# A change to a kernel

A Trainium2 kernel in Tile. Each change is traced through the code before it is run; then its result is given, and at the end why.

## The inputs

From the reference program:

~~~python
D_MODEL = 2048
BATCH = 1
SEQ = 256
DEPTH = 1
HEAD_DIM = 128
ATTN_HEADS = 8
ATTN_KV_HEADS = 2
ATTN_GROUP = ATTN_HEADS // ATTN_KV_HEADS
WINDOW = 128
ATTN_BLOCK = 128
N_BUCKETS = 32
MAX_DISTANCE = 128
DN_HEADS = 8
DN_KEY_DIM = 128
DN_VAL_DIM = 128
CONV_WIDTH = 5
DN_CHUNK = 64
MIX_WIDTH = ATTN_HEADS * HEAD_DIM + DN_HEADS * DN_VAL_DIM
PEER_HEADS = 8
PEER_NKEYS = 128
PEER_EXPERTS = PEER_NKEYS * PEER_NKEYS
PEER_QDIM = 256
PEER_HALF = PEER_QDIM // 2
PEER_TOPK = 16
PEER_BLOCK = 128
DEEPNORM_ALPHA = (2.0 * DEPTH) ** 0.25
DEEPNORM_BETA = (8.0 * DEPTH) ** -0.25
LN_EPS = 1e-5
RMS_EPS = 1e-6
SPLIT_SIZES = (ATTN_HEADS * HEAD_DIM, ATTN_KV_HEADS * HEAD_DIM, ATTN_KV_HEADS * HEAD_DIM,
               DN_HEADS * DN_KEY_DIM, DN_HEADS * DN_KEY_DIM, DN_HEADS * DN_VAL_DIM, DN_HEADS * DN_VAL_DIM,
               2 * DN_HEADS, 2 * DN_HEADS)
IN_WIDTH = int(sum(SPLIT_SIZES))
SPLIT_POINTS = tuple(int(c) for c in np.cumsum(SPLIT_SIZES)[:-1])
def setup_inputs(seed: int = 0) -> dict:
    key = jax.random.key(seed)
    ks = jax.random.split(key, 17)
    f32 = jnp.float32
    nrm = lambda k, shape, scale: jax.random.normal(k, shape, f32) * scale
    x = nrm(ks[0], (BATCH, SEQ, D_MODEL), 1.0)
    w_in = nrm(ks[1], (DEPTH, D_MODEL, IN_WIDTH), D_MODEL ** -0.5)
    conv_w = nrm(ks[2], (DEPTH, CONV_WIDTH, CONV_CH), CONV_WIDTH ** -0.5)
    a_log = jnp.log(jax.random.uniform(ks[3], (DEPTH, 2, DN_HEADS), f32, 1.0, 16.0))
    dt = jnp.exp(jax.random.uniform(ks[4], (DEPTH, 2, DN_HEADS), f32, math.log(1e-3), math.log(1e-1)))
    dt_bias = dt + jnp.log(-jnp.expm1(-dt))
    dn_norm_w = 1.0 + nrm(ks[5], (DEPTH, DN_VAL_DIM), 0.02)
    attn_sink = nrm(ks[6], (DEPTH, ATTN_HEADS), 0.5)
    rel_bias = nrm(ks[7], (N_BUCKETS, ATTN_HEADS), 0.5)
    w_out = nrm(ks[8], (DEPTH, MIX_WIDTH, D_MODEL), MIX_WIDTH ** -0.5 * DEEPNORM_BETA)
    ln1_g = 1.0 + nrm(ks[9], (DEPTH, D_MODEL), 0.02)
    ln1_b = nrm(ks[10], (DEPTH, D_MODEL), 0.02)
    peer_wq = nrm(ks[11], (DEPTH, D_MODEL, PEER_HEADS * PEER_QDIM), D_MODEL ** -0.5)
    peer_keys = nrm(ks[12], (DEPTH, 2, PEER_NKEYS, PEER_HALF), PEER_HALF ** -0.5)
    peer_u = nrm(ks[13], (DEPTH, PEER_EXPERTS, D_MODEL), D_MODEL ** -0.5)
    peer_v = nrm(ks[14], (DEPTH, PEER_EXPERTS, D_MODEL), DEEPNORM_BETA * PEER_HEADS ** -0.5)
    ln2_g = 1.0 + nrm(ks[15], (DEPTH, D_MODEL), 0.02)
    ln2_b = nrm(ks[16], (DEPTH, D_MODEL), 0.02)
    return {"x": x, "w_in": w_in, "conv_w": conv_w, "a_log": a_log, "dt_bias": dt_bias,
            "dn_norm_w": dn_norm_w, "attn_sink": attn_sink, "rel_bias": rel_bias, "w_out": w_out,
            "ln1_g": ln1_g, "ln1_b": ln1_b, "peer_wq": peer_wq, "peer_keys": peer_keys,
            "peer_u": peer_u, "peer_v": peer_v, "ln2_g": ln2_g, "ln2_b": ln2_b}
def setup_inputs(seed=0):
    import zlib
    import numpy as np
    out = dict(_drawn_inputs(seed))
    spreads = {}
    factors = {'dn_norm_w': 7.108, 'attn_sink': 41.436, 'ln2_g': 7.541, 'ln2_b': 7.966, 'rel_bias': 4.424}
    for name, (base, spread) in spreads.items():
        noise = np.random.default_rng([zlib.crc32(name.encode()), seed]).standard_normal(out[name].shape)
        drawn = base * np.exp(spread * noise) if base else spread * noise
        out[name] = __import__('jax').numpy.asarray(drawn.astype(out[name].dtype))
    for name, factor in factors.items():
        out[name] = (out[name] * factor).astype(out[name].dtype)
    return out
~~~

## The kernel

This version passes the check below. Parts that the changes do not touch are left out, as marked.

~~~python
from collections import deque
from contextlib import ExitStack
import numpy as np
import concourse.bass as bass
from concourse import mybir
F32 = mybir.dt.float32
F32R = mybir.dt.float32r
BF16 = mybir.dt.bfloat16
F16 = mybir.dt.float16
U32 = mybir.dt.uint32
I32 = mybir.dt.int32
AF = mybir.ActivationFunctionType
ALU = mybir.AluOpType
AX = mybir.AxisListType
PSUM = bass.MemoryType.PSUM
DRAM = bass.MemoryType.DRAM
P = 128
T = 256
TB = 2
D = 2048
# ... lines 21 to 24 left out
ALPHA = 2.0 ** 0.25
# ... lines 26 to 30 left out
NJ = 128
JH = 64
AHEAD = 200
# ... lines 34 to 38 left out
WARM = 12
WARM1 = 10
UP = 2
DECAYS = {(1, 1): (2, 3), (2, 1): (3, 4), (3, 1): (4, 5), (3, 4): (5, 6), (4, 1): (6, 8)}
EXPS = {(2, 4): (2, 4), (4, 4): (4, 8)}
DEEP = 8
LATE = 4
# ... lines 46 to 53 stand in the diff
    nc = tc.nc
    show = dbg or (lambda *_: None)
    ctx = ExitStack()
    with ctx:
        base = ctx.enter_context(tc.tile_pool(name="base", bufs=1))
        stm = ctx.enter_context(tc.tile_pool(name="stm", bufs=2))
        sml = ctx.enter_context(tc.tile_pool(name="sml", bufs=2))
        psum = ctx.enter_context(tc.tile_pool(name="psum", bufs=4, space=PSUM))
        dram = ctx.enter_context(tc.tile_pool(name="dram", bufs=1, space=DRAM))
# ... lines 63 to 66 left out
        def fps():
            turn[1] += turn[0]
            return (gps, sps)[turn[1] % 2]()
        def cps():
            t = psum.tile([P, 512], F32, tag="c", name="cps", bufs=4)
            return t
        def sps():
            t = psum.tile([P, 512], F32, tag="s", name="sps", bufs=2)
            return t
        def row(src):
            return bass.AP(tensor=src.tensor, offset=src.offset, ap=[[0, P], [1, D]])
        share = [128]
        depth = [stm, 4]
        def stream(src, w=512, into=None):
            n = src.shape[1]
            raw = stm.tile([P, 1024], F32, tag="raw", name="raw", bufs=3)
            nc.sync.dma_start(raw[:, :n], src)
            parts = []
            for c in range(0, n, w):
# ... lines 86 to 90 left out
                m = w - share[0]
                with tc.high_priority(offset=AHEAD):
                    nc.scalar.activation(hi[:, :w], raw[:, c:c + w], AF.Copy)
                    nc.vector.tensor_sub(lo[:, :m], raw[:, c:c + m], hi[:, :m].bitcast(F32))
                    if m < w:
                        nc.gpsimd.tensor_sub(lo[:, m:w], raw[:, c + m:c + w], hi[:, m:w].bitcast(F32))
                parts.append((hi, lo))
            return parts
        def stationary(src):
            for half in range(2):
                parts = stream(src[half])
                for k in range(8):
                    hi, lo = parts[k // 4]
                    c = slice(k % 4 * P, k % 4 * P + P)
                    yield half * 8 + k, hi[:, c], lo[:, c]
        def block(src, m2):
            ps = fps()
            for kt, hi, lo in stationary(src):
# ... lines 109 to 117 left out
        def pieces(src, m2):
            ps = fps()
            for kt, hi, lo in stationary(src):
                for i, (w, s) in enumerate(((hi, 0), (hi, 1), (lo, 0))):
# ... lines 122 to 126 left out
        def narrow(src, m2):
            gen = pieces(src, m2)
            while True:
                try:
                    next(gen)
                except StopIteration as e:
                    return e.value
        def w_out_mms(acc, parts, p, first, last, tbs=(0, 1)):
            for c, (hi, lo) in enumerate(parts):
                for tb in tbs:
                    r = slice(tb * P, tb * P + P)
                    for j, (n, w) in enumerate(((0, hi), (0, lo), (1, hi))):
                        nc.tensor.matmul(acc[tb], mix2[:, p * 2 + c, n, r], w, start=first and c + j == 0,
                                         stop=last and c == 1 and j == 2)
        def w_out_quarter(q, acc):
            for p in ORDER:
                w_out_mms(acc, stream(a["w_out"][q, p]), p, p == ORDER[0], p == ORDER[-1])
                yield
        def gather(ps, out):
            tmp = uw.tile([P, T], F32, tag="tmp", name="tmp")
            nc.scalar.activation(tmp, ps[:, T:], AF.Copy)
            nc.vector.tensor_add(out, ps[:, :T], tmp)
        ident = base.tile([P, P], F32)
        nc.gpsimd.dma_start(ident, a["c_ident"])
        mhalf = base.tile([P, 4], F32)
        nc.vector.memset(mhalf, -0.5)
        def scales(st):
# ... lines 154 to 160 left out
            nc.vector.scalar_tensor_tensor(nb, mv[:, 0:1], -1.0, rs, op0=ALU.mult, op1=ALU.mult)
            return rs, nb, mv[:, 0:1]
        mpool = ctx.enter_context(tc.tile_pool(name="mpool", bufs=1))
        x2 = mpool.tile([P, KT, 2, T], F32R, tag="m2", name="x2")
        hnat_d = dram.tile([T, D], F32)
        fd = dram.tile([AH, 511], F32)
        fw_d = dram.tile([AH, P, 512], F32)
        lsc = dram.tile([DH, 4, 4, 32, 32], F32)
        xsc = dram.tile([DH, 4, 4, 32, 32], F32)
        V = nc.vector
        G = nc.gpsimd
        with tc.tile_pool(name="mixp", bufs=1) as mixp:
            mix2 = mixp.tile([P, KT, 2, T], F32R)
            with tc.tile_pool(name="fc", bufs=1) as fc, tc.tile_pool(name="fw", bufs=2) as fw:
# ... lines 175 to 177 left out
                def load_x(k, n):
                    raw = big("xr").rearrange("p (k u) t -> p k (u t)", u=2)[:, :n]
                    nc.sync.dma_start(raw, a["xT"][:, k * T:(k + n) * T].rearrange("p (k t) -> p k t", t=T))
                    return k, n, raw
                def split_x(k, n, raw):
                    nc.scalar.activation(x2[:, k:k + n, 0], raw, AF.Copy)
                    nc.vector.tensor_sub(x2[:, k:k + n, 1], raw, x2[:, k:k + n, 0].bitcast(F32))
                rest = fw.tile([P, 512], BF16, tag="c2", name="rest", bufs=5)
                V.memset(rest, 0.0)
                pw = cps()
                for _ in range(WARM):
# ... lines 189 to 191 left out
                pav = [gps() for _ in range(TB)]
                share[0] = 0
                xs = [load_x(*XP[0])]
                for m, (k0, n) in enumerate(WAV):
# ... lines 196 to 198 left out
                    if m + 1 < len(XP):
                        xs.append(load_x(*XP[m + 1]))
                    for k, (hi, lo) in enumerate(parts):
                        kt = k0 + k
                        c = slice(0, 288)
                        for tb in range(TB):
                            r = slice(tb * P, tb * P + P)
# ... lines 206 to 209 left out
                for tb in range(TB):
                    V.tensor_copy(ba[:, tb], pav[tb][:, 256:288])
                    nc.scalar.activation(avs[:, tb].rearrange("p g d -> p (g d)"), pav[tb][:, :256], AF.Copy)
                share[0] = 128
# ... lines 214 to 217 left out
                cut = np.cumsum([0, 16, 16, 2 * P, 120, 3 * P, 1, AH])
                part = [cst[:, i:j] for i, j in zip(cut[:-1], cut[1:])]
                dtb, nea, nw, sink = part[0], part[1], part[5], part[6]
                negm, lvl = (part[i].rearrange("p (n i) -> p n i", i=P) for i in (2, 4))
                tri = fw.tile([P, 2, P], F32, tag="c2", name="tri", bufs=5)
                nc.gpsimd.dma_start(tri, a["c_tri"])
                cw = part[3].rearrange("p (n i) -> p n i", i=5)
# ... lines 225 to 235 left out
                b16 = lambda t: t[:, None, :].to_broadcast([P, TB, 16])
# ... lines 237 to 243 left out
                V.scalar_tensor_tensor(y, z, -1.0, z, op0=ALU.mult, op1=ALU.max)
# ... lines 245 to 274 left out
                def decay(h):
# ... lines 276 to 280 left out
                    for tb in range(TB):
                        for d in range(2):
                            m = tb * 2 + d
                            col = gc[:, tb, d * 8 + h:d * 8 + h + 1]
# ... lines 285 to 358 left out
                def substitute(h0):
                    hs = slice(h0, h0 + GROUP)
                    n = GROUP * 16
                    rows = lambda t: t[:n].rearrange("p m i -> p (m i)")
# ... lines 363 to 382 left out
                def chain(h):
                    kq, rv, brk = kqs[:, h], rvs[:, h], brks[:, h]
                    lt = lm[:, h]
                    flat = lambda t: t.rearrange("p m i -> p (m i)")
# ... lines 387 to 392 left out
                    def off(x, li):
                        pp = cps()
# ... lines 395 to 452 left out
                    ob = fw.tile([P, TB, P], F32, tag="t1", name="ob", bufs=8)
# ... lines 454 to 519 left out
                def attend(h, qa):
                    bias = fw.tile([P, 384], F32, tag="bias", name="bias")
                    nc.gpsimd.dma_start(bias, bass.AP(tensor=fw_d.tensor, offset=fw_d.offset + h * P * 512 + 127,
                                                      ap=[[511, P], [1, 384]]))
                    kv = h // 4
                    pss = sps()
# ... lines 526 to 529 left out
                    for qb in range(TB):
                        c0 = (1 - qb) * P
                        V.scalar_tensor_tensor(sc[:, qb], psv[:, qb], QK_SCALE, bias[:, c0:c0 + T],
                                               op0=ALU.mult, op1=ALU.add)
                    mx = fw.tile([P, TB], F32, tag="mx", name="mx")
                    V.reduce_max(mx, sc, axis=AX.X)
                    V.tensor_scalar(mx, mx, sink[:, h:h + 1], -1.0, op0=ALU.max, op1=ALU.mult)
# ... lines 537 to 544 left out
                    for qb in range(TB):
                        nc.scalar.activation(sc[:, qb], sc[:, qb], AF.Copy, scale=den[:, qb:qb + 1])
                    yield
                    ppt = sps()
# ... lines 549 to 553 left out
                    nc.scalar.activation(pt.rearrange("p k t -> p (k t)"), ppt, AF.Copy)
                    yield
                    po = sps()
                    for kb in range(2):
                        nc.tensor.matmul(po[:, :T], avs[:, kb, kv], pt[:, kb], start=kb == 0, stop=kb == 1)
                    nc.scalar.activation(mix2[:, h, 0], po[:, :T], AF.Copy)
                    V.tensor_sub(mix2[:, h, 1], po[:, :T], mix2[:, h, 0].bitcast(F32))
                    yield
                def pump(gen, n):
                    for _ in range(n):
                        next(gen, None)
                turn[0] = True
                preps = [prepare(h) for h in range(DH)]
                next(preps[0])
                pg = cps()
# ... lines 569 to 587 left out
                pgt = cps()
# ... lines 589 to 602 left out
                for h in range(DH + 1):
                    for n, i in enumerate((h, h, h - 1, h - 1, h)):
                        if 0 <= i < DH and (h or n):
                            next(preps[i], None)
# ... lines 607 to 612 left out
                share[0] = 256
                for h, n in enumerate((10, 6, 4, 3, 3, 2, 4)):
# ... lines 615 to 617 left out
                share[0] = 128
                def pairs():
                    for h in range(0, DH, 2):
                        for _ in zip(chain(h), chain(h + 1)):
# ... lines 622 to 627 left out
                def attention():
                    qa = yield from query_block(0)
                    for h in range(AH):
                        gen = attend(h, qa)
                        next(gen)
# ... lines 633 to 635 left out
                        for _ in gen:
                            yield
                for k, _ in enumerate(attention()):
# ... lines 639 to 646 left out
                for _ in chains:
                    pass
                pump(first, 8)
            show("mix2", mix2.bitcast(F32))
            with tc.tile_pool(name="lnp", bufs=1) as lnp:
                hx = lnp.tile([P, TB, D], F32)
# ... lines 653 to 656 left out
                accs += [[cps(), cps()], [cps(), cps()], [sps(), sps()]]
                st = [lnp.tile([P, 4, 6], F32, name=f"st{tb}") for tb in range(TB)]
                h2 = mpool.tile([P, KT, 2, T], F32R, tag="m2", name="h2")
                def drain(tb, q):
                    c = slice(q * 512, q * 512 + 512)
                    V.scalar_tensor_tensor(hx[:, tb, c], hx[:, tb, c], ALPHA, accs[q][tb], op0=ALU.mult, op1=ALU.add)
# ... lines 663 to 668 left out
                def norm1(tb):
                    if tb:
                        pw = sps()
# ... lines 672 to 674 left out
                    rs, nb, _ = scales(st[tb])
                    for q in range(4):
                        y = hx[:, tb, q * 512:q * 512 + 512]
                        nc.scalar.activation(y, y, AF.Identity, scale=rs, bias=nb)
                        pth = cps()
# ... lines 680 to 683 left out
                        for k in range(4):
                            kt = q * 4 + k
                            V.tensor_scalar(ht[:, k], pv4[:, k], gb1[:, 0, kt:kt + 1], gb1[:, 1, kt:kt + 1],
                                            op0=ALU.mult, op1=ALU.add)
                        o = lambda s: h2[:, q * 4:q * 4 + 4, s, tb * P:tb * P + P]
                        nc.scalar.activation(o(0), ht, AF.Copy)
                        V.tensor_sub(o(1), ht, o(0).bitcast(F32))
                    nc.gpsimd.dma_start(hnat_d[tb * P:tb * P + P], hx[:, tb])
                for _ in w_out_quarter(1, accs[1]):
                    pass
                drains(0)
                held = {}
                for n, _ in enumerate(w_out_quarter(2, accs[2])):
# ... lines 697 to 699 left out
                for tb in range(TB):
                    for n, p in enumerate(ORDER):
                        if p not in held:
                            held[p] = hold(p)
                        w_out_mms(accs[3], held[p], p, n == 0, n == 7, (tb,))
                    if tb == 0:
                        drains(2)
                    drain(tb, 3)
                    norm1(tb)
# ... lines 709 to 724 stand in the diff
        jt = up.tile([P, T], F16)
# ... lines 726 to 731 stand in the diff
        uw = rctx.enter_context(tc.tile_pool(name="uwr", bufs=2))
        rt = rctx.enter_context(tc.tile_pool(name="rt", bufs=2))
        keys = rt.tile([P, 2, P], F32, tag="keys", name="keys", bufs=1)
        nc.gpsimd.dma_start(keys, a["keysT"])
        rout = [[rt.tile([P, 8, 16], F32, tag=f"r{n}{tb}", name="rout", bufs=1) for n in "ijg"] for tb in range(TB)]
        scs = {}
        def q_block(h, part):
            qt = rt.tile([P, T], F32, tag="qt", name="qt", bufs=3)
            nc.scalar.activation(qt, narrow(a["wq"][h * 2 + part], h2), AF.Copy)
            return h, part, qt
        def score(h, part, qt):
            if part == 0:
                scs[h] = [cps(), None]
            pss = scs[h][0]
            for tb in range(TB):
                nc.tensor.matmul(pss[:, (tb * 2 + part) * P:(tb * 2 + part + 1) * P], qt[:, tb * P:tb * P + P],
                                 keys[:, part], start=True, stop=True)
            if part == 1:
                sc = rt.tile([P, TB, 2, P], F32, tag="sc", name="sc", bufs=8)
                nc.scalar.activation(sc.rearrange("p a b c -> p (a b c)"), pss, AF.Copy)
                scs[h][1] = sc
        def top16(src, val, idx, w):
            V.max(val[:, 0:8], src)
            V.max_index(idx[:, 0:8], val[:, 0:8], src)
            V.match_replace(w, val[:, 0:8], src, -3.0e38)
            V.max(val[:, 8:16], w)
            V.max_index(idx[:, 8:16], val[:, 8:16], w)
        def route(h):
            sc = scs[h][1]
            for tb in range(TB):
                sv = rt.tile([P, 2, 16], F32, tag="sv", name="sv")
                si = rt.tile([P, 2, 16], U32, tag="si", name="si")
                w = rt.tile([P, 256], F32, tag="w", name="w")
                for part in range(2):
                    top16(sc[:, tb, part], sv[:, part], si[:, part], w[:, :P])
                yield
                cd = rt.tile([P, 16, 16], F32, tag="cd", name="cd")
                V.tensor_add(cd, sv[:, 0, :, None].to_broadcast([P, 16, 16]),
                             sv[:, 1, None, :].to_broadcast([P, 16, 16]))
                ti = rt.tile([P, 3, 16], U32, tag="ti", name="ti")
                top16(cd.rearrange("p a b -> p (a b)"), rout[tb][2][:, h], ti[:, 0], w)
                V.tensor_single_scalar(ti[:, 1], ti[:, 0], 4, op=ALU.logical_shift_right)
                V.tensor_single_scalar(ti[:, 2], ti[:, 0], 15, op=ALU.bitwise_and)
                ab = rt.tile([P, 2, 16], F16, tag="ab", name="ab")
                V.tensor_copy(ab, ti[:, 1:3])
                sf = rt.tile([P, 2, 16], F16, tag="sf", name="sf")
                V.tensor_copy(sf, si)
                yield
                oh = rt.tile([P, 2, 16, 16], F16, tag="oh", name="oh")
                for part in range(2):
                    V.tensor_tensor(oh[:, part], ab[:, part, :, None].to_broadcast([P, 16, 16]), iota16,
                                    op=ALU.is_equal)
                    V.tensor_tensor(oh[:, part], oh[:, part], sf[:, part, None, :].to_broadcast([P, 16, 16]),
                                    op=ALU.mult)
                    V.tensor_reduce(rout[tb][part][:, h], oh[:, part], axis=AX.X, op=ALU.add)
                yield
        def gates(tb):
            gv = rout[tb][2]
            b8 = lambda x: x.to_broadcast([P, 8, 16])
            top = rt.tile([P, 8, 1], F32, tag="top", name="top")
            V.tensor_copy(top, gv[:, :, 0:1])
            V.tensor_tensor(gv, gv, b8(top), op=ALU.subtract)
            nc.scalar.activation(gv, gv, AF.Exp)
            sm = rt.tile([P, 8], F32, tag="sm", name="sm")
            V.tensor_reduce(sm, gv, axis=AX.X, op=ALU.add)
            V.reciprocal(sm, sm)
            V.tensor_tensor(gv, gv, b8(sm[:, :, None]), op=ALU.mult)
            show(f"ri{tb}", rout[tb][0])
            show(f"rj{tb}", rout[tb][1])
            show(f"rg{tb}", gv)
            pr = cps()
            for n in range(3):
                nc.tensor.transpose(pr[:, n * P:n * P + P], rout[tb][n].rearrange("p h s -> p (h s)"), ident)
            r = slice(tb * P, tb * P + P)
            V.tensor_copy(it[:, r], pr[:, 0:P])
            V.tensor_copy(jt[:, r], pr[:, P:2 * P])
# ... lines 808 to 825 stand in the diff
                    for n in range(2):
# ... lines 827 to 833 stand in the diff
                else:
                    V.scalar_tensor_tensor(dst, pvw, 1 / GATE, dst, op0=ALU.mult, op1=ALU.mult)
                yield
        def u_block(j):
            if routing[0]:
                act = narrow(a["u"][j], h2)
            else:
                act = uw.tile([P, T], F32, tag="act", name="act")
# ... lines 842 to 877 stand in the diff
            pc = sps()
            nc.tensor.matmul(pc[:JH, 0:2], used, one, start=True, stop=True)
            cnt = up.tile([JH, 1], F32, tag="cnt", name="cnt")
            V.tensor_copy(cnt, pc[:JH, 0:1])
# ... lines 882 to 919 stand in the diff
            for c0 in range(0, D, m):
                if w["split"]:
                    hi = w["pool"].tile([P, m], F32R, tag="vhi", name="vhi", bufs=w["split"])
                    lo = w["pool"].tile([P, m], F32R, tag="vlo", name="vlo", bufs=w["split"])
                else:
                    hi = stm.tile([P, m], F32R, tag="hi", name="hi", bufs=4)
                    lo = stm.tile([P, m], F32R, tag="lo", name="lo", bufs=4)
                with tc.high_priority(offset=AHEAD):
                    nc.scalar.activation(hi, raw[:, c0:c0 + m], AF.Copy)
                    V.tensor_sub(lo, raw[:, c0:c0 + m], hi.bitcast(F32))
                for n in range(m // 512):
                    r = slice(n * 512, n * 512 + 512)
                    yield c0 // 512 + n, hi[:, r], lo[:, r]
        def add(out, wh, wl, parts, first, last):
            for n, hi, lo in parts:
                for i, (x, y) in enumerate(((wh, hi), (wh, lo), (wl, hi))):
                    nc.tensor.matmul(out[n], x, y, start=first and i == 0, stop=last and i == 2)
        kit = [None]
        def value_sum(h, tb, first, last):
            n = CAP // 2
            rows, parts, raws = {}, {}, {}
# ... lines 941 to 974 stand in the diff
        def blocks():
            last = None
            for h in range(8):
                for part in range(2):
                    q = q_block(h, part)
                    if last:
# ... lines 981 to 983 left out
            for j in range(NJ):
# ... lines 985 to 987 left out
                done[0] = j + 1
                yield
        done = [0]
        turn[:] = True, 0
        share[0] = 256
        work = blocks()
        next(work), next(work), next(work)
        depth[:] = deep, DEEP
        for h in range(8):
            for n, _ in enumerate(route(h)):
                if n != 3:
                    next(work)
        for tb in range(TB):
            gates(tb)
            next(work)
        rctx.close()
        routing[0] = False
        depth[:] = stm, 4
# ... lines 1006 to 1086 stand in the diff
        tail = mpool.tile([P, 4, D], F32, tag="m2", name="tail")
        st = [vw.tile([P, 4, 6], F32, name=f"st{tb}", bufs=1) for tb in range(TB)]
        def load_tail():
            for k in range(2):
                for n in range(2):
                    nc.sync.dma_start(tail[:, n], hnat_d[n * P:n * P + P]) if k == 0 else None
                    yield
                for n in range(2, 4):
                    nc.sync.dma_start(tail[:, n], row(a["ln2" if k else "ln1"][n - 2]))
                    yield
                if k == 0:
                    for n, op in ((2, ALU.mult), (3, ALU.add)):
                        for c in range(0, D, 1024):
                            nc.gpsimd.tensor_tensor(tail[:, 0:2, c:c + 1024], tail[:, 0:2, c:c + 1024],
                                                    tail[:, n:n + 1, c:c + 1024].to_broadcast([P, TB, 1024]), op=op)
                    for _ in range(16):
                        yield
        def finish_columns(tb, k, c0, c1, rs, nb, pool):
            y = tail[:, tb, c0:c1]
            g, b = tail[:, 2, c0:c1], tail[:, 3, c0:c1]
            if pool:
                nc.scalar.activation(y, y, AF.Identity, scale=rs, bias=nb[0])
                nc.gpsimd.tensor_tensor(y, y, g, op=ALU.mult)
                nc.gpsimd.tensor_tensor(y, y, b, op=ALU.add)
            else:
                V.scalar_tensor_tensor(y, y, nb[1], g, op0=ALU.subtract, op1=ALU.mult)
                V.scalar_tensor_tensor(y, y, rs, b, op0=ALU.mult, op1=ALU.add)
            (nc.scalar if k and pool else nc.sync).dma_start(a["out"][tb * P:tb * P + P, c0:c1], y)
        def combine(tb, scale):
            for n in range(4):
                y = tail[:, tb, n * 512:n * 512 + 512]
                if scale is not None:
                    V.scalar_tensor_tensor(y, y, scale, acc[tb][n], op0=ALU.mult, op1=ALU.add)
                yield V.bn_stats(st[tb][:, n], y)
        def finish_rows(tb, k, scale=ALPHA):
            for _ in combine(tb, scale):
                pass
# ... lines 1124 to 1126 left out
        over = up.tile([P, 1], I32, name="over")
        def any_over():
            most = up.tile([P, 1], F32, name="most")
            V.reduce_max(most, totals, axis=AX.X)
            V.tensor_single_scalar(over, most, CAP * P + 0.5, op=ALU.is_gt)
        def fallback():
            rv = nc.values_load(over[0:1, 0:1], min_val=0, max_val=1)
            with tc.If(rv > 0):
# ... lines 1135 to 1162 stand in the diff
        fallback()
def _masks():
    i = np.arange(P)
    r, c = i[:, None], i[None, :]
    f = np.float32
    tri = np.stack([r <= c, r >= c], 1).astype(f)
    neg = np.where(tri > 0, f(0), f(NEG)).astype(f)
    lvl = np.stack([((r // (2 * b) == c // (2 * b)) & (r // b > c // b)).astype(f) for b in (32, 64)]
                   + [(r // 32 == c // 32).astype(f)], 1)
    return tri, neg, lvl
def _bucket():
    oh = np.zeros((33, 511), np.float32)
    for n in range(511):
# ... lines 1176 to 1179 left out
        else:
            k = d if d < 8 else min(15, 8 + sum(d >= t for t in (12, 16, 23, 32, 46, 64, 91)))
# ... lines 1182 to 1186 left out
def layout(inputs):
    import ml_dtypes
    i = {k: np.asarray(v) for k, v in inputs.items()}
    x = i["x"].reshape(T, D)
    w = i["w_in"][0]
    tri, neg, lvl = _masks()
    row = lambda t: np.broadcast_to(t.reshape(1, -1), (P, t.size))
    consts = [row(i["dt_bias"]), row(i["a_log"]), neg,
              i["conv_w"][0].reshape(5, 24, P).transpose(2, 1, 0), lvl, i["dn_norm_w"], row(i["attn_sink"])]
    r = {
        "xT": x.reshape(T, KT, P).transpose(2, 1, 0).reshape(P, KT * T),
        "x": x,
        "wT": _blocks(np.concatenate([w[:, :1280], w[:, 1536:5632]], 1)),
        "w_av": np.concatenate([w[:, 1280:1536], w[:, 5632:]], 1).reshape(KT, P, 288).transpose(1, 0, 2)
                .reshape(P, KT * 288),
        "rel_bias": i["rel_bias"],
        "w_out": i["w_out"][0].reshape(KT // 2, 2, P, 4, 512).transpose(3, 0, 2, 1, 4).reshape(4, KT // 2, P, 1024),
        "ln1": np.stack([i["ln1_g"].reshape(D), i["ln1_b"].reshape(D)]),
        "ln1_gb": np.stack([i[n].reshape(KT, P).T for n in ("ln1_g", "ln1_b")], 1),
        "wq": _blocks(i["peer_wq"][0]),
        "keysT": i["peer_keys"][0].transpose(2, 0, 1),
# ... lines 1208 to 1214 stand in the diff
        "c_bucket": _bucket(),
        "c_tri": tri,
        "c_sel": np.tile(np.eye(32, dtype=np.float32), (3, 1)).astype(ml_dtypes.bfloat16),
        "c_iota": np.tile(np.arange(P, dtype=np.float32), (P, 1)).astype(np.float16),
    }
    return {k: np.ascontiguousarray(v) for k, v in r.items()}
def kernel(**inputs):
# ... lines 1222 to 1226 left out
    a = {k: nc.dram_tensor(k, v.shape, mybir.dt.from_np(v.dtype), kind="ExternalInput").ap()
         for k, v in arrays.items()}
    a["out"] = nc.dram_tensor("out", (T, D), F32, kind="ExternalOutput").ap()
# ... lines 1230 to 1232 left out
    return r.results[0]["out"].reshape(1, T, D)
~~~

## The check

Each version is built for the chip and then run in the instruction-level simulator with its race detector on. The run must end, and the outputs must be finite and agree with the reference within bounds. A version can fail by a data race, a semaphore race, a deadlock, NaN or inf, wrong values, a read of memory that it has not written, or a refusal by the build. The simulator fills memory that was never written with NaN and refuses most reads of bytes that still belong to an earlier tile. Tile gives a tile its slot at its first write; tiles of one tag take their slots in the order in which the code first writes them, while other ready work may be reordered; a deadlock over slots is found when the kernel is built.

## Change 1, to the kernel above

~~~diff
--- before.py
+++ after.py
@@ -46,8 +46,8 @@
 HOLD = 4
 CAP = 40
 NL = JH * P
-READY = 36
-MIX = 40
+READY = 27
+MIX = 29
 CUTS = [[(0, 512, 0), (1024, 1536, 1), (512, 1024, 0), (1536, 2048, 1)],
         [(1664, 2048, 1), (0, 640, 0), (640, 1280, 0), (1280, 1664, 0)]]
 def build(tc, a, dbg=None):
@@ -709,16 +709,14 @@
         show("hnat", hnat_d)
         up = ctx.enter_context(tc.tile_pool(name="up", bufs=1))
         slots = []
-        cell = lambda h, j, tb: slots[h][:, j, tb] if h else slots[0][tb][:, j]
+        cell = lambda h, j, tb: slots[1][:, tb, j] if h else slots[0][tb][:, j]
         strict = up.tile([P, P], F32)
         nc.gpsimd.dma_start(strict, a["c_strict"])
-        back = up.tile([P, JH], F32)
-        nc.gpsimd.dma_start(back, a["c_back"])
         one = up.tile([P, 2], F32)
         V.memset(one, 1.0)
-        places = [up.tile([P, TB, JH], U32, name=f"places{h}") for h in range(2)]
         totals = up.tile([P, 4], F32)
-        rows_d = [[dram.tile([NL, P + 1], F32, name=f"rows{h}{tb}") for tb in range(TB)] for h in range(2)]
+        ids = [[[up.tile([P, CAP], U32, name=f"id{n}{h}{tb}") for n in "vw"] for tb in range(TB)] for h in range(2)]
+        rows_d = [[dram.tile([NL + 1, P], F32, name=f"rows{h}{tb}") for tb in range(TB)] for h in range(2)]
         iota = up.tile([P, P], F16)
         nc.gpsimd.dma_start(iota, a["c_iota"])
         it = up.tile([P, T], F16)
@@ -726,6 +724,13 @@
         gp = up.tile([P, 2, T], F16)
         twin = up.tile([P, P, 2], F16)
         V.tensor_copy(twin, iota[:, :, None].to_broadcast([P, P, 2]))
+        col = up.tile([P, 1], F32)
+        nc.gpsimd.dma_start(col, a["c_col"])
+        zero = up.tile([1, P], F32)
+        V.memset(zero, 0.0)
+        for h in range(2):
+            for tb in range(TB):
+                nc.gpsimd.dma_start(rows_d[h][tb][NL:NL + 1], zero)
         iota16 = iota[:, None, :16].to_broadcast([P, 16, 16])
         rctx = ExitStack()
         deep = rctx.enter_context(tc.tile_pool(name="deep", bufs=1))
@@ -808,18 +813,21 @@
             pg = pr[:, 2 * P:3 * P]
             V.tensor_scalar_mul(gp[:, 0, r], pg, GATE)
             V.scalar_tensor_tensor(gp[:, 1, r], pg, GATE, gp[:, 0, r], op0=ALU.mult, op1=ALU.subtract)
+        pair = lambda x, n: x.rearrange("p (g u) -> p g u", u=2)[:, :, None, :].to_broadcast([P, 4, n, 2])
+        def one_hot(x):
+            t = uw.tile([P, 4, P, 2], F16, tag="oa", name="oa", bufs=1)
+            V.tensor_tensor(t, twin[:, None].to_broadcast([P, 4, P, 2]), pair(x, P), op=ALU.is_equal)
+            return t
         def spread(stage):
             j0 = JH if stage else 0
             for t0 in range(0, T, 8):
                 pgm = cps()
-                pair = lambda x, n: x.rearrange("p (g u) -> p g u", u=2)[:, :, None, :].to_broadcast([P, 4, n, 2])
                 ts = slice(t0, t0 + 8)
-                oa = uw.tile([P, 4, P, 2], F16, tag="oa", name="oa", bufs=1)
-                V.tensor_tensor(oa, twin[:, None].to_broadcast([P, 4, P, 2]), pair(it[:, ts], P), op=ALU.is_equal)
-                ob = uw.tile([P, 4, JH, 2], F16, tag="obb", name="obb")
+                oa = one_hot(it[:, ts])
+                gb = uw.tile([P, 3, 4, JH, 2], F16, tag="gb", name="gb")
+                ob = gb[:, 2]
                 V.tensor_tensor(ob, twin[:, None, j0:j0 + JH].to_broadcast([P, 4, JH, 2]), pair(jt[:, ts], JH),
                                 op=ALU.is_equal)
-                gb = uw.tile([P, 2, 4, JH, 2], F16, tag="gb", name="gb")
                 for n in range(2):
                     V.tensor_tensor(gb[:, n], ob, pair(gp[:, n, ts], JH), op=ALU.mult)
                 for t in range(8):
@@ -827,7 +835,7 @@
                         nc.tensor.matmul(pgm[:, t * JH:t * JH + JH], oa[:, t // 2, :, t % 2],
                                          gb[:, n, t // 2, :, t % 2], start=n == 0, stop=n == 1)
                 c = slice(t0 % P, t0 % P + 8)
-                dst = slots[1][:, :, t0 // P, c] if stage else slots[0][t0 // P][:, :, c]
+                dst = slots[1][:, t0 // P, :, c] if stage else slots[0][t0 // P][:, :, c]
                 pvw = pgm.rearrange("p (t j) -> p j t", t=8)
                 if stage:
                     nc.scalar.activation(dst, pvw, AF.Copy, scale=1 / GATE)
@@ -842,36 +850,21 @@
                 gather(block(a["u"][j], h2), act)
             if j < JH:
                 for tb in range(TB):
-                    nc.scalar.activation(cell(0, j, tb)[:, :P], act[:, tb * P:tb * P + P], AF.Gelu)
+                    nc.scalar.activation(cell(0, j, tb), act[:, tb * P:tb * P + P], AF.Gelu)
             else:
                 nc.scalar.activation(act, act, AF.Gelu)
-                both = slots[1][:, j - JH, :, :P]
+                both = slots[1][:, :, j - JH]
                 (V if light[0] else nc.gpsimd).tensor_tensor(both, both, act.rearrange("p (b t) -> p b t", b=TB),
                                                             op=ALU.mult)
-                for tb in range(TB):
-                    todo[2].append((1, tb, j - JH))
         light = [False]
         routing = [True]
-        todo = [deque(), deque(), deque()]
-        def number(t, h, n):
-            nc.gpsimd.iota(t.bitcast(I32), [[1, JH], [0, n]] if n > 1 else [[1, JH]], base=h * JH,
-                           channel_multiplier=NJ)
-        def place(h, tb, j):
-            d = nc.gpsimd.indirect_dma_start(
-                out=rows_d[h][tb], out_offset=bass.IndirectOffsetOnAxis(ap=places[h][:, tb, j:j + 1], axis=0),
-                in_=cell(h, j, tb), in_offset=None)
-            tc.declare_no_dep(d.ins, group=f"rows{h}{tb}", reason="each row of a list is written once")
-            tc.add_to_no_dep_group(f"rows{h}{tb}", d.ins)
-        def send(n, kinds=(0, 1, 2)):
-            for _ in range(n):
-                q = next((todo[k] for k in kinds if todo[k]), None)
-                if q is None:
-                    return
-                place(*q.popleft())
+        def send(h, tb, j0, j1):
+            src = slots[1][:, tb, j0:j1] if h else slots[0][tb][:, j0:j1]
+            nc.gpsimd.dma_start(rows_d[h][tb][:NL].rearrange("(i j) t -> i j t", j=JH)[:, j0:j1], src)
         def positions(h, tb):
             used = up.tile([P, JH], F32, tag="used", name="used")
             for j0 in range(0, JH, 8):
-                src = slots[1][:, j0:j0 + 8, tb, :P] if h else slots[0][tb][:, j0:j0 + 8, :P]
+                src = slots[1][:, tb, j0:j0 + 8] if h else slots[0][tb][:, j0:j0 + 8]
                 V.tensor_reduce(used[:, j0:j0 + 8], src, axis=AX.X, op=ALU.max, apply_absolute_value=True)
                 yield
             V.tensor_single_scalar(used, used, 0.0, op=ALU.not_equal)
@@ -882,38 +875,72 @@
             pp = sps()
             nc.tensor.matmul(pp[:, :JH], strict, used, start=True, stop=False)
             nc.tensor.matmul(pp[:, :JH], cnt.to_broadcast([JH, P]), strict[:JH, :JH], start=False, stop=True)
-            gap = up.tile([P, JH], F32, tag="gap", name="gap")
-            V.scalar_tensor_tensor(gap, used, 1.0, back, op0=ALU.subtract, op1=ALU.mult)
-            V.tensor_tensor(places[h][:, tb], pp[:, :JH], gap, op=ALU.subtract)
-            n = h * 2 + tb
+            V.tensor_scalar(used, used, 1.0, -4.0 * NL, op0=ALU.subtract, op1=ALU.mult)
+            rank = up.tile([P, 3, JH], U32, tag="rank", name="rank")
+            V.tensor_tensor(rank[:, 0], pp[:, :JH], used, op=ALU.add)
             pt = sps()
             nc.tensor.matmul(pt[:, 0:2], cnt.to_broadcast([JH, P]), one[:JH], start=True, stop=True)
+            n = h * 2 + tb
             V.tensor_copy(totals[:, n:n + 1], pt[:, 0:1])
+            V.tensor_single_scalar(rank[:, 1], rank[:, 0], 127, op=ALU.bitwise_and)
+            V.tensor_single_scalar(rank[:, 2], rank[:, 0], 7, op=ALU.logical_shift_right)
+            part = up.tile([P, 2, JH], F16, tag="part", name="part")
+            V.tensor_copy(part, rank[:, 1:3])
+            yield
+            got = up.tile([P, 2, CAP], F32, tag="got", name="got")
+            for j0 in range(0, JH, 8):
+                js = slice(j0, j0 + 8)
+                oa = one_hot(part[:, 0, js])
+                rc = uw.tile([P, 3, 4, JH, 2], F16, tag="gb", name="rc")[:, :, :, :CAP]
+                V.tensor_tensor(rc[:, 0], twin[:, None, :CAP].to_broadcast([P, 4, CAP, 2]), pair(part[:, 1, js], CAP),
+                                op=ALU.is_equal)
+                V.tensor_scalar_mul(rc[:, 1], rc[:, 0], col)
+                V.tensor_tensor(rc[:, 2], rc[:, 0], pair(iota[:, js], CAP), op=ALU.mult)
+                pi = sps()
+                for t in range(8):
+                    nc.tensor.matmul(pi[:, :2 * CAP], oa[:, t // 2, :, t % 2], rc[:, 1:3, t // 2, :, t % 2],
+                                     start=t == 0, stop=t == 7)
+                flat = got.rearrange("p n c -> p (n c)")
+                if j0:
+                    V.tensor_add(flat, pi[:, :2 * CAP], flat)
+                else:
+                    V.tensor_copy(flat, pi[:, :2 * CAP])
+                yield
+            none = up.tile([P, CAP], F32, tag="none", name="none")
+            V.tensor_single_scalar(none, got[:, 0], 0.0, op=ALU.is_equal)
+            V.tensor_scalar(got[:, 1], got[:, 1], 1.0, float(h * JH - P), op0=ALU.mult, op1=ALU.add)
+            w = up.tile([P, CAP], F32, tag="wid", name="wid")
+            V.scalar_tensor_tensor(w, got[:, 0], float(P), got[:, 1], op0=ALU.mult, op1=ALU.add)
+            V.tensor_scalar_max(ids[h][tb][0], w, 0.0)
+            V.scalar_tensor_tensor(w, got[:, 0], float(JH), got[:, 1], op0=ALU.mult, op1=ALU.add)
+            V.tensor_scalar_add(w, w, float(P - JH - h * JH))
+            V.scalar_tensor_tensor(ids[h][tb][1], none, float(NL + JH), w, op0=ALU.mult, op1=ALU.add)
             yield
         sctx = [ctx.enter_context(ExitStack()) for _ in range(2)]
         slots.append([None, None])
         for tb in (1, 0):
-            t = sctx[1 - tb].enter_context(tc.tile_pool(name=f"sp0{tb}", bufs=1, side="right")).tile(
-                [P, JH, P + 1], F32, name=f"slots0{tb}")
-            number(t[:, :, P], 0, 1)
-            slots[0][tb] = t
+            slots[0][tb] = sctx[1 - tb].enter_context(tc.tile_pool(name=f"sp0{tb}", bufs=1, side="right")).tile(
+                [P, JH, P], F32, name=f"slots0{tb}")
         acc = [None, None]
         experts = a["v"]
-        def rows_of(w, src, n):
-            t = w["pool"].tile([P, 2, P + 1], F32, tag="w", name="w", bufs=3)
-            nc.sync.dma_start(t[:, :n], src.rearrange("(c p) d -> p c d", p=P))
+        def rows_of(w, h, tb, k):
+            t = w["pool"].tile([P, 2, P], F32, tag="w", name="w")
+            for c in range(2):
+                nc.gpsimd.indirect_dma_start(
+                    out=t[:, c], out_offset=None, in_=rows_d[h][tb],
+                    in_offset=bass.IndirectOffsetOnAxis(ap=ids[h][tb][1][:, k * 2 + c:k * 2 + c + 1], axis=0))
             return t
         def row_parts(w, t, n):
             wh = w["pool"].tile([P, 2, P], F32R, tag="wh", name="wh")
             wl = w["pool"].tile([P, 2, P], F32R, tag="wl", name="wl")
-            nc.scalar.activation(wh[:, :n], t[:, :n, :P], AF.Copy)
-            V.tensor_sub(wl[:, :n], t[:, :n, :P], wh[:, :n].bitcast(F32))
+            nc.scalar.activation(wh[:, :n], t[:, :n], AF.Copy)
+            V.tensor_sub(wl[:, :n], t[:, :n], wh[:, :n].bitcast(F32))
             return wh, wl
-        def fetch(w, t, c):
+        def fetch(w, h, tb, c):
             raw = w["pool"].tile([P, D], F32, tag="vraw", name="vraw", bufs=w["raw"])
             nc.gpsimd.indirect_dma_start(
                 out=raw, out_offset=None, in_=experts,
-                in_offset=bass.IndirectOffsetOnAxis(ap=t[:, c, P:P + 1].bitcast(U32), axis=0))
+                in_offset=bass.IndirectOffsetOnAxis(ap=ids[h][tb][0][:, c:c + 1], axis=0))
             return raw
         def halves(w, raw):
             m = w["cols"]
@@ -941,34 +968,28 @@
             def load(k):
                 if k < n:
                     with tc.high_priority(offset=AHEAD):
-                        rows[k] = kit[0], rows_of(kit[0], rows_d[h][tb][k * 2 * P:(k * 2 + 2) * P], 2)
-            def get(c):
-                if c < CAP:
-                    with tc.high_priority(offset=AHEAD):
-                        w, t = rows[c // 2]
-                        raws[c] = w, fetch(w, t, c % 2)
+                        rows[k] = kit[0], rows_of(kit[0], h, tb, k)
             def cut(k):
                 if k < n:
-                    w, t = rows[k]
+                    w, t = rows.pop(k)
                     parts[k] = row_parts(w, t, 2)
             def top_up(c):
-                while c < CAP and c // 2 in rows and sum(w is rows[c // 2][0] for w, _ in raws.values()) < (
-                        rows[c // 2][0]["raw"] - 1):
-                    get(c)
+                while c < CAP and sum(w is kit[0] for w, _ in raws.values()) < kit[0]["raw"] - 1:
+                    with tc.high_priority(offset=AHEAD):
+                        raws[c] = kit[0], fetch(kit[0], h, tb, c)
                     c += 1
                 return c
-            for k in range(3):
-                load(k)
+            upto = top_up(0)
+            load(0)
+            load(1)
             yield
-            upto = top_up(0)
             cut(0)
-            yield
             for c in range(CAP):
                 w, raw = raws.pop(c)
                 upto = top_up(upto)
                 if c % 2 == 0:
                     cut(c // 2 + 1)
-                    load(c // 2 + 3)
+                    load(c // 2 + 2)
                 wh, wl = parts[c // 2]
                 add(acc[tb], wh[:, c % 2], wl[:, c % 2], halves(w, raw), first and c == 0, last and c == CAP - 1)
                 yield
@@ -1006,81 +1027,62 @@
         uctx = ExitStack()
         uw = uctx.enter_context(tc.tile_pool(name="uw", bufs=2))
         sp1 = uctx.enter_context(tc.tile_pool(name="sp1", bufs=1))
-        t = sp1.tile([P, JH, TB, P + 1], F32, name="slots1")
-        number(t[:, :, :, P], 1, TB)
-        slots.append(t)
-        share[0] = 128
+        slots.append(sp1.tile([P, TB, JH, P], F32, name="slots1"))
+        share[0] = 256
         extra = []
         def more(n):
-            for _ in range(n):
-                for g in extra:
-                    next(g, None)
+            while n and extra:
+                if next(extra[0], True):
+                    extra.pop(0)
+                else:
+                    n -= 1
         for n, _ in enumerate(spread(1)):
-            if done[0] < JH:
-                next(work)
-                more(1)
-            if n % 16 == 15:
-                extra.append(positions(1, n // 16))
+            next(work)
+            more(1)
+            if n == 15:
+                extra.append(positions(1, 0))
         while done[0] < JH:
             next(work)
             more(1)
-        share[0] = 0
+        more(JH)
         sp = spread(0)
+        steps = 0
         vs = va = None
         for b in range(NJ - JH):
             next(work)
-            if b < 16 or 20 <= b < 36:
-                next(sp)
-            if b < 16:
-                more(1)
-            if b == 15:
-                more(JH // 8)
-                extra.append(positions(0, 0))
-            if 16 <= b < 20:
+            for _ in range((b + 1) * 4 // 3 - b * 4 // 3):
+                if next(sp, True) is None:
+                    steps += 1
+                    if steps % 16 == 0:
+                        tb = steps // 16 - 1
+                        for j0 in range(0, JH, 16):
+                            send(0, tb, j0, j0 + 16)
+                        extra.append(positions(0, tb))
+            more(2)
+            if b == 24:
+                extra.append(positions(1, 1))
+            if b % 8 == 1 and b > 8:
+                for tb in range(TB):
+                    send(1, tb, b - 9, b - 1)
+            if b == READY:
                 light[0] = True
-                more(2)
-            if b == 19:
-                more(2)
-                todo[0].extend((0, 0, j) for j in range(JH))
-            if b == 35:
-                for _ in sp:
-                    pass
-                extra.append(positions(0, 1))
-            if 36 <= b < 40:
-                more(2)
-            if b == 39:
-                more(2)
-                todo[1].extend((0, 1, j) for j in range(JH))
-            if 8 <= b < 20:
-                send(3)
-            elif b == 36:
-                send(JH, (0,))
-            elif b >= 20:
-                send(4)
-            if b == READY:
+                share[0] = 128
                 sctx[1].close()
                 vs = sctx[1].enter_context(tc.tile_pool(name="vs", bufs=2, side="right"))
                 kit[0] = dict(pool=vs, raw=3, split=0, cols=512)
+                acc[0] = [cps() for _ in range(4)]
                 va = value_sum(0, 0, True, False)
                 next(va)
-            if b == READY + 2:
-                next(va)
-                acc[0] = [cps() for _ in range(4)]
             if b >= MIX:
                 next(va)
-                if b % 2:
+                if b % 8 == 0:
                     next(va)
+        for tb in range(TB):
+            send(1, tb, JH - 8, JH)
+        more(JH)
+        for _ in va:
+            pass
         acc[1] = [gps(), gps(), sps(), sps()]
-        assert not todo[0] and not todo[1]
-        vb = value_sum(0, 1, True, False)
-        for n, _ in enumerate(va):
-            send(2)
-            if n in (1, 3):
-                next(vb)
-        assert not todo[1]
-        for n in range(CAP):
-            next(vb)
-            send(1 + n // (CAP - 1) * JH)
         uctx.close()
         vw = ctx.enter_context(tc.tile_pool(name="vw", bufs=2))
         kit[0] = dict(pool=vw, raw=4, split=3, cols=1024)
@@ -1135,28 +1137,36 @@
                 for _ in load_tail():
                     pass
                 for tb in range(TB):
-                    for _ in combine(tb, ALPHA):
+                    y = tail[:, tb]
+                    V.tensor_scalar_mul(y, y, ALPHA)
+                    for h in range(2):
+                        with tc.For_i(0, JH, 1) as j:
+                            w = kit[0]
+                            t = w["pool"].tile([P, 2, P], F32, tag="w", name="w")
+                            nc.sync.dma_start(t[:, 0:1], rows_d[h][tb][:NL].rearrange("(i j) t -> i j t", j=JH)[
+                                :, bass.ds(j, 1)])
+                            raw = w["pool"].tile([P, D], F32, tag="vraw", name="vraw", bufs=w["raw"])
+                            nc.sync.dma_start(raw.rearrange("p (o d) -> p o d", o=1),
+                                              experts.rearrange("(i j) d -> i j d", j=NJ)[
+                                                  :, h * JH:h * JH + JH][:, bass.ds(j, 1)])
+                            wh, wl = row_parts(w, t, 1)
+                            add(acc[tb], wh[:, 0], wl[:, 0], halves(w, raw), True, True)
+                            for n in range(4):
+                                z = tail[:, tb, n * 512:n * 512 + 512]
+                                V.tensor_add(z, z, acc[tb][n])
+                    for _ in combine(tb, None):
                         pass
-                    for h in range(2):
-                        with tc.For_i(CAP * P, NL, P) as c:
-                            t = rows_of(kit[0], rows_d[h][tb][bass.ds(c, P)], 1)
-                            wh, wl = row_parts(kit[0], t, 1)
-                            raw = fetch(kit[0], t, 0)
-                            add(acc[tb], wh[:, 0], wl[:, 0], halves(kit[0], raw), True, True)
-                            for n in range(4):
-                                y = tail[:, tb, n * 512:n * 512 + 512]
-                                V.tensor_add(y, y, acc[tb][n])
                 for k, tb in enumerate((1, 0)):
                     finish_rows(tb, k, None)
         tails = load_tail()
         def tick(gen):
             for _ in gen:
                 next(tails, None)
-        tick(vb)
+        tick(value_sum(0, 1, True, False))
         tick(value_sum(1, 1, False, True))
         any_over()
         vc = value_sum(1, 0, False, True)
-        next(vc), next(vc)
+        next(vc)
         finish_rows(1, 0)
         tick(vc)
         finish_rows(0, 1)
@@ -1208,7 +1218,7 @@
         "u": i["peer_u"][0].reshape(P, NJ, 2, KT // 2, P).transpose(1, 2, 4, 3, 0).reshape(NJ, 2, P, 1024),
         "v": i["peer_v"][0],
         "c_strict": np.triu(np.ones((P, P), np.float32), 1),
-        "c_back": (NL - 1 - np.arange(JH)[None, :] * P - np.arange(P)[:, None]).astype(np.float32),
+        "c_col": np.arange(1, P + 1, dtype=np.float32)[:, None],
         "ln2": np.stack([i["ln2_g"].reshape(D), i["ln2_b"].reshape(D)]),
         "c_ident": np.eye(P, dtype=np.float32),
         "consts": np.concatenate([t.reshape(P, -1) for t in consts], 1),
~~~

### Trace

1. Hunks in order.
- READY goes 36→27 and MIX 40→29.
- `cell`, `places`, `back` and `rows_d` change. `rows_d` becomes [NL+1, P], and eight U32 `ids` tiles [P, 40] are added.
- `col` and `zero` are added, with a DMA of `zero` into row NL.
- `one_hot` is factored out; `gb` becomes [P,3,4,JH,2] and absorbs `obb`.
- `slots[1]` is now [P, TB, JH, P].
- The scatter `place` becomes the dense DMA `send`. `positions` now inverts ranks into `ids`.
- `rows_of` and `fetch` gather through `ids`; tag "w" drops to 2 buffers.
- `value_sum` and the main schedule are rewritten.
- The fallback recomputes every cell.
- `c_back` becomes `c_col`.

2. Names and shapes. Does anything still read a removed name? `back`, `places`, `todo`, `number` and `place` have no printed reader left. `c_col` holds 1..128 as [128,1], matching `col`. `dst = slots[1][:, t0 // P, :, c]` is [P,64,8], like `pvw`. `both = slots[1][:, :, j - JH]` is [P,2,128], like the rearranged `act`. This closes.

3. Rank arithmetic. `pp[i,j]` counts used cells with smaller i in column j, plus all of the earlier columns. An unused cell has (0-1)*(-32768) = 32768 added, a used one -0. Both `nc.tensor.matmul` reads of `used` precede the in-place rewrite, and Tile orders that write after them. `rank >> 7` is at least 256 and at most 320 for unused cells, exact in F16 and never below CAP = 40. The low part is at most 127.

4. Inversion. `oa[i,g,q,u]` is 1 where the low part equals q; `rc[:,0]` is 1 where the high part equals c. `rc[:,1]` carries i+1 (at most 128) and `rc[:,2]` carries j (at most 63), all exact in F16. The tile is sliced to CAP = 40 of JH = 64. The matmul writes 80 fp32 columns, one group per `pi`: start at t=0, stop at t=7. No second group is open in that bank. Each (q,c) receives at most one used cell over eight j0 trips, so `got` is exact. j0=0 copies and the later trips add, so `got` is never read unwritten. The moving operand is [P,2,40] against a flat 80-column output; the element counts agree, and the Trainium skill does not say that the shapes must match. This stays a small build risk.

5. Index formulas, h=1, i=3, j=5. `got` = (4,5); got1 becomes 5+64-128 = -59. The expert id is 4*128-59 = 453 = 3*128+64+5. The row is 4*64-59 = 197, plus 128-64-64 = 0, giving 197 = 3*64+5. Correct.
Empty entry, h=0: got = (0,0) and got1 = -128. The id is max(-128,0) = 0. The row is -128+64 = -64, then 8256-64 = 8192 = NL, the zero row. For h=1, got1 = -64 and the added constant is 0, so the row is again 8192. `rows_d` has 8193 rows, so it is in bounds, and its bytes come from the `zero` DMA. Weight 0 times a finite row of v adds nothing.

6. Does every row get written before a gather? `send(0, tb, j0, j0 + 16)` covers 0..63 in four pieces. For half 1, b=9 sends 0..8, b=17 sends 8..16, and b=57 sends 48..56; the closing `send(1, tb, JH - 8, JH)` gives 56..64. At b=9, block j=64+9 has been traced, so columns 0..8 are already multiplied. Destination row i*64+j takes the source cell (i,j). Dense sends write unused cells as well.

7. Spread order. Can a block with j≥64 multiply before `spread(1)` writes its gate? `next(work)` is now unconditional. Before it come 3 + 8*5 + 2 = 45 calls. Lines 981 to 983 are left out. However, `route(0)` needs `scs[0][1]` after three calls, which fits one yield per q block, sixteen in all. That leaves 29 u blocks; 29+32 = 61 < 64. The suspicion closes under that reading, and `while done[0] < JH` brings it to 64.

8. Stage 0 steps. Cumulative count is (b+1)*4//3: 16 at b=11, 32 at b=23. At b=11 the tokens of tb=0 are complete, so send and positions see final cells. At b=23 the same holds for tb=1. `next(sp, True) is None` counts real yields only.

9. `more`. A bare yield gives None, which decrements n; exhaustion gives True, which pops. Only `extra[0]` advances, so the single-buffer `used`, `rank`, `part` and `got` never serve two generators. `positions` has 8+1+8+1 = 18 yields. (1,0) starts at n=16 and the `while done[0] < JH` loop drains it. (0,0) ends at b=19. (0,1) runs b=23..31. (1,1) runs about b=32..40. `ids[0][0]` exists before READY=27. Does (1,1), reading partly multiplied columns, break the lists? A zero product removes a cell that contributes zero, and (1,0) sees pure gates. Either is valid.

10. READY. `sctx[1]` holds sp00, since tb=0 enters `sctx[1 - 0]`. Its last reads are the send and reductions, traced by b=15. `vs` needs 3*8192 + 2*1024 for w + 4*1024 for wh and wl = 30720 bytes, inside the freed 32768. `acc[0]` takes all four c banks; spread's last `cps()` is at b=23 and `positions` uses `sps()`, so no slot is starved.

11. `value_sum` slots. First call: fetches 0 and 1 (raw 3, limit 2), then rows 0 and 1 fill both w slots. Second call: cut(0) frees one; at c=0 fetch 2 takes the third raw slot, cut(1) runs, and load(2) reuses rows 0. At c=1 fetch 3 needs raw 0, whose add is already traced. At c=2, cut(2) needs wh 0, last read at c=1; load(3) needs rows 1, cut at c=0. Last trips: cut(20) and load(20+) are refused by `k < n`. No wait points forward. Calls on `va`: 1 + 35 (b=29..63) + 4 (b=32,40,48,56) = 40 of 41 yields, so no StopIteration; `for _ in va` ends it before `kit` changes. `acc[1]` then takes g and s banks after `more(JH)`.

12. Space, spread phase, by bytes:
- mpool 32768, stm 12288+16384 = 28672, slots 65536+65536.
- uw: tmp 2048, act 2048, oa 2048, gb 6144 = 12288. Subtotal 204800.
- up is about 7080 raw, about 7232 with small tiles rounded to 32 bytes.
- `ident` and `mhalf` about 544.

The sum is about 212576 against about 208 KiB (the Trainium skill's SBUF page: 224 less 16 KiB). The `sml` tiles are in left-out lines and should be a few hundred bytes. The old version came to about 928 bytes less. It fits on these numbers, with little room.

13. Fallback. `y` is scaled by ALPHA, then every (h,j) adds row (i,j) times expert i*128+h*64+j, covering all 16384 experts once. `add(..., True, True)` restarts each bank before each `V.tensor_add`. `combine(tb, None)` only takes statistics. Consistent.

14. Weighing. No fault is established. The riskiest new access is the gather of `rows_d` through `ids[h][tb][1]`; it closes on `float(NL + JH)` landing on the zero row and on the sends covering all columns. What remains is the tight SBUF total and the matmul operand shape, both matters for the build. The forecast is a pass.

Verdict before the run: it passes the check (chance of passing: 76 in 100).

### Result

The version passed the check.

## Why change 1 passed

A near version was refused by the build:

~~~text
ValueError: Not enough space for pool "sp1" with 64 kb per partition, max_allocated=0 in MemoryType.SB. There was 62.125 kb per partition left
  Pool allocated at kernel.py:1029
  line 1241, in kernel: build(tc, a)
  line 57, in build: with ctx:
~~~

From that version to this one:

~~~diff
--- before.py
+++ after.py
@@ -717,5 +717,5 @@
         totals = up.tile([P, 4], F32)
         ids = [[[up.tile([P, CAP], U32, name=f"id{n}{h}{tb}") for n in "vw"] for tb in range(TB)] for h in range(2)]
-        rows_d = [[dram.tile([NL + P, P], F32, name=f"rows{h}{tb}") for tb in range(TB)] for h in range(2)]
+        rows_d = [[dram.tile([NL + 1, P], F32, name=f"rows{h}{tb}") for tb in range(TB)] for h in range(2)]
         iota = up.tile([P, P], F16)
         nc.gpsimd.dma_start(iota, a["c_iota"])
@@ -825,8 +825,8 @@
                 ts = slice(t0, t0 + 8)
                 oa = one_hot(it[:, ts])
-                ob = uw.tile([P, 4, JH, 2], F16, tag="obb", name="obb")
+                gb = uw.tile([P, 3, 4, JH, 2], F16, tag="gb", name="gb")
+                ob = gb[:, 2]
                 V.tensor_tensor(ob, twin[:, None, j0:j0 + JH].to_broadcast([P, 4, JH, 2]), pair(jt[:, ts], JH),
                                 op=ALU.is_equal)
-                gb = uw.tile([P, 2, 4, JH, 2], F16, tag="gb", name="gb")
                 for n in range(2):
                     V.tensor_tensor(gb[:, n], ob, pair(gp[:, n, ts], JH), op=ALU.mult)
@@ -892,5 +892,5 @@
                 js = slice(j0, j0 + 8)
                 oa = one_hot(part[:, 0, js])
-                rc = uw.tile([P, 3, 4, CAP, 2], F16, tag="rc", name="rc", bufs=1)
+                rc = uw.tile([P, 3, 4, JH, 2], F16, tag="gb", name="rc")[:, :, :, :CAP]
                 V.tensor_tensor(rc[:, 0], twin[:, None, :CAP].to_broadcast([P, 4, CAP, 2]), pair(part[:, 1, js], CAP),
                                 op=ALU.is_equal)
~~~

The tightest place is SBUF when `sp1` opens. The message states the rule: pool `sp1` needs 64 kb per partition and the near version had 62.125 kb left, 1.875 kb or 1920 bytes short.

The near version kept a tile of its own for the inversion, `[P, 3, 4, CAP, 2]` in F16 with `bufs=1`: 3\*4\*40\*2\*2 = 1920 bytes, exactly the shortfall. This version writes `rc = uw.tile([P, 3, 4, JH, 2], F16, tag="gb", name="rc")[:, :, :, :CAP]`, so the inversion reuses the slots of `gb`.

Widening `gb` to three planes costs nothing. Its two buffers take 2\*3072 = 6144 bytes, while the near version's `obb` (2\*1024) and two-plane `gb` (2\*2048) also took 6144. The saving is therefore the full 1920 bytes, and by the message's figure exactly 64 kb remains for `slots1`, with nothing to spare.

Sharing the tag is safe in the code: each `spread` or `positions` trip writes and consumes its tile before it yields, and the slice covers the 40 columns written and read.

The gathers hold because empty entries get `float(NL + JH)` and land on row NL, which `zero` fills, and the sends cover every column.

On a chip. No chip run of this version is shown, and a pass in the simulator leaves that open.

The trace in hindsight. Step 12 decided it: its 212576 bytes recount correctly and leave only a few hundred bytes below about 208 KiB before the `sml` tiles, whose lines are left out. The near version's message implies exactly 64 kb was free here, so those unseen items take what remained. The result settles that doubt and the build's acceptance of the `[P, 2, 40]` operand against 80 flat columns in step 4. Step 7 rested on left-out lines for its sixteen q-block yields; the pass agrees with it but does not count them. The fallback of step 13 was not shown to be executed.

To carry over. When a change adds scratch tiles to a pool opened before a large one, add up the bytes at that moment, and check whether the new tile can share a tag whose tiles are consumed before the next is written.
